# A change to a kernel

A Trainium2 kernel in Tile. Each change is traced through the code before it is run; then its result is given, and at the end why.

## The inputs

From the reference program:

~~~python
D_MODEL = 1024
BATCH = 1
SEQ = 512
DEPTH = 2
DA_HEADS = 4
DA_QK_DIM = 64
DA_V_DIM = 2 * DA_QK_DIM
DA_ROT_DIM = DA_QK_DIM // 4
ROPE_THETA = 500000.0
Q_BLOCK = 128
RET_HEADS = 4
RET_QK_DIM = 32
RET_V_DIM = 2 * RET_QK_DIM
RET_THETA = 10000.0
RET_CHUNK = 128
POOL_GROUPS = 4
POOL_DIM = 64
POOL_WINDOWS = (2, 4, 8, 16)
DA_WIDTH = DA_HEADS * DA_V_DIM
RET_WIDTH = RET_HEADS * RET_V_DIM
POOL_WIDTH = POOL_GROUPS * POOL_DIM
MIX_WIDTH = DA_WIDTH + RET_WIDTH + POOL_WIDTH
SPLIT_SIZES = (DA_HEADS * 2 * DA_QK_DIM, DA_HEADS * 2 * DA_QK_DIM, DA_WIDTH,
               RET_HEADS * RET_QK_DIM, RET_HEADS * RET_QK_DIM, RET_WIDTH, RET_WIDTH,
               POOL_WIDTH)
IN_WIDTH = 2560
D_FF = 2816
CONV_WIDTH = 3
EPS = 1e-6
N_META = 16
GRID_W = 64
GLA_HEADS = 4
GLA_DK = 64
GLA_DV = 128
GLA_KEY = GLA_HEADS * GLA_DK
GLA_VAL = GLA_HEADS * GLA_DV
GLA_RANK = 16
GLA_TAU = 16.0
CHUNK = 64
ATT_HEADS = 8
ATT_KV_HEADS = 2
HEAD_DIM = 64
ATT_Q = ATT_HEADS * HEAD_DIM
def setup_inputs(seed=0):
    out = dict(first_inputs(seed))
    for name, value in second_inputs(seed + 1).items():
        if name != "x":
            out[name + "_2"] = value
    return out
def setup_inputs(seed=0):
    import zlib
    import numpy as np
    out = dict(_drawn_inputs(seed))
    spreads = {}
    factors = {'meta_tokens_2': 3.312,
     'norm_gains_2': 4.562,
     'gla_b2_2': 5.688,
     'gla_gn_2': 8.0,
     'q_norm_2': 8.0,
     'k_norm_2': 8.0,
     'b_merge_2': 8.0,
     'final_norm_2': 2.731}
    for name, (base, spread) in spreads.items():
        noise = np.random.default_rng([zlib.crc32(name.encode()), seed]).standard_normal(out[name].shape)
        drawn = base * np.exp(spread * noise) if base else spread * noise
        out[name] = __import__('jax').numpy.asarray(drawn.astype(out[name].dtype))
    for name, factor in factors.items():
        out[name] = (out[name] * factor).astype(out[name].dtype)
    return out
~~~

## The kernel

This version passes the check below. Parts that the changes do not touch are left out, as marked.

~~~python
import math
from contextlib import ExitStack
import numpy as np
import concourse.bacc as bacc
import concourse.bass as bass
import concourse.tile as tile
from concourse import mybir
from concourse._compat import with_exitstack
from concourse.bass_utils import run_bass_kernel_spmd
F32 = mybir.dt.float32
F32R = mybir.dt.float32r
BF16 = mybir.dt.bfloat16
I32 = mybir.dt.int32
AF = mybir.ActivationFunctionType
ALU = mybir.AluOpType
AX = mybir.AxisListType
PSUM = bass.MemoryType.PSUM
D = 1024
NX = 512
NMETA = 16
T2 = NX + NMETA
NK = 8
DFF = 2816
NF = DFF // 128
L = 2
EPS = 1e-6
LAM_INIT = [0.8 - 0.6 * math.exp(-0.3 * l) for l in range(L)]
# ... lines 28 to 30 left out
SW16 = [(i + 16) % 32 for i in range(32)]
NSLOT = 63
FA = (1.5, 0.8), (1.5, 0.8)
FQ = 4.0, 4.0
LAG = 2
PO = ()
PR = 0
NO = 2
NR = 5
FRL = 1.5
FRN = 2.0
VG = 3
RG = 9
FG = (2.5, 1.0)
FR = 0.0
WB = {1024: {"raw": 3, "whi": 5, "wlo": 5}, 512: {"raw": 6, "sum": 4, "whi": 8, "wlo": 8}}
LEAD = 6
USES = {"p1": ("a",), "p2": ("b",), "p6": ("s2",), "p5": ("s1",), "p7": ("s3",), "p4": ("d",), "p3": ("s4",), "g": "ab", "u": "cd"}
ROUNDS = (8, 16, NF)
DIRECT = (0, 1), (3,)
ORD = "f A0 B0 C1 D1 f E2 F2 G3"
VQ = 1
UO = ((0, 1, 2, 3),) * 3 + ((3, 2, 1, 0),)
FD = (1.3, 1.3, 1.3, 1.3, 1.3, 1.3)
MID = 4
class Net:
    def __init__(self, ctx, tc, d):
        nc = self.nc = tc.nc
        self.tc = tc
        self.d = d
        self.n = 0
        self.xp = ctx.enter_context(tc.tile_pool(name="xp", bufs=1))
        self.cp = ctx.enter_context(tc.tile_pool(name="cp", bufs=1))
        self.sp = ctx.enter_context(tc.tile_pool(name="sp", bufs=NSLOT))
        self.mp = ctx.enter_context(tc.tile_pool(name="mp", bufs=24))
        self.qp = ctx.enter_context(tc.tile_pool(name="qp", bufs=8))
# ... lines 67 to 72 left out
        self.got = {}
        self.forms = None
        self.early = 3
        self.pinned = False
        self.last = {}
        self.cst = self.cp.tile([128, 144], F32, name="cst")
        self.v2 = self.cp.tile([128, 2 * V2 + 8], F32, name="v2")
        self.v1 = self.slot("v1")
        self.xt = [self.xp.tile([128, T2], F32, name=f"xt{k}") for k in range(NK)]
        nc.scalar.dma_start(self.v1[:, : 2 * V1], d["vec1"])
        nc.gpsimd.dma_start(self.cst, d["cst"])
        nc.scalar.dma_start(self.v2, d["vec2"])
        self.pre = []
# ... lines 86 to 89 left out
    def begin(self, srcs, T, g):
# ... lines 91 to 94 left out
        for k in range(0, NK, 2):
            for i, ((raw, _, _), s) in enumerate(zip(ws, srcs)):
                o = 128 * k % self.wu
                nc.sync.dma_start(raw[128 * k // self.wu][:, o : o + 256], s[:, 128 * k : 128 * k + 256])
                if i == 0:
                    nc.sync.dma_start(self.xt[k][:, :NX], self.d["x"][k])
            nc.sync.dma_start(self.xt[k + 1][:, :NX], self.d["x"][k + 1])
        for k in range(NK):
            nc.gpsimd.dma_start(self.xt[k][:, NX:T2], self.d["meta"][k])
# ... lines 104 to 116 left out
    def nm(self, s):
        self.n += 1
        return f"{s}_{self.n}"
    def slot(self, name, dt=F32):
        return self.sp.tile([128, T2], dt, tag="s", name=self.nm(name))
    def small(self, name, dt=F32):
        return self.mp.tile([128, 32], dt, tag="m", name=self.nm(name))
    def sq128(self, name):
        return self.qp.tile([128, 128], F32, tag="q", name=self.nm(name))
    def units(self, n):
        if n != self.wu:
            self.wstack.close()
            self.wu = n
            self.wp = self.wstack.enter_context(self.tc.tile_pool(name=f"wp{self.nm('u')}", bufs=1))
    def psum(self, block):
        if block == self.block:
            return
        self.pstack.close()
        self.block = block
        mk = lambda n, b: self.pstack.enter_context(self.tc.tile_pool(name=n, bufs=b, space=PSUM))
        if block == 1:
            self.psF, self.psA = mk("psF", 2), mk("psA", 4)
        else:
            self.psP = mk("psP", 3)
        self.psS = mk(f"psS{block}", 2)
    def P(self, name):
        return self.psP.tile([128, 2, 512], F32, tag="P", name=self.nm(name))
    def S(self, name):
        return self.psS.tile([128, 512], F32, tag="S", name=self.nm(name))
    def F(self, name):
        return self.psF.tile([128, 512], F32, tag="F", name=self.nm(name))
    def A(self, name):
        return self.psA.tile([128, 512], F32, tag="A", name=self.nm(name))
    @staticmethod
    def flat(p):
        return p.rearrange("p a b -> p (a b)")[:, 256 : 256 + T2]
    def fill(self, us):
        while us > 0:
            c = next(self.filler, None)
            if c is None:
                return
            us -= c
    def need(self, *keys):
        for k in keys:
            while k not in self.got:
                if next(self.filler, None) is None and k not in self.got:
                    raise KeyError(k)
        r = [self.got.pop(k) for k in keys]
        return r if len(r) > 1 else r[0]
    def drain(self):
        for _ in self.filler:
            pass
    def table(self, f, r):
        self.nc.scalar.activation(self.small("tab")[:1, :1], r[:1, :1], f, scale=0.0)
    def wload(self, src):
        if self.pre:
            return self.pre.pop(0)
        w = []
        for c in range(0, src.shape[-1], self.wu):
            n = min(self.wu, src.shape[-1] - c)
            raw, hi, lo = (self.wtile(t) for t in ("raw", "whi", "wlo"))
            self.nc.sync.dma_start(raw[:, :n], src[:, c : c + n])
            self.wsplit(raw, hi, lo, slice(0, n))
            w.append((hi, lo))
        return tuple(zip(*w))
    def wtiles(self):
        return tuple([self.wtile(t) for _ in range(1024 // self.wu)] for t in ("raw", "whi", "wlo"))
    def wtile(self, n):
        dt = F32 if n in ("raw", "sum") else F32R
        return self.wp.tile([128, self.wu], dt, tag=n, name=self.nm(n), bufs=WB[self.wu][n])
    def wcol(self, w, c, n):
        u, o = c // self.wu, c % self.wu
        return w[u][:, o : o + n]
    def wsplit(self, raw, hi, lo, c):
        h = self.nc.scalar.activation(hi[:, c], raw[:, c], AF.Copy)
        l = self.nc.vector.tensor_tensor(out=lo[:, c], in0=raw[:, c], in1=hi[:, c], op=ALU.subtract)
        return h, l
    def split(self, a, name):
        nc = self.nc
        T = a.shape[-1]
        h = self.slot(name + "h", F32R)
        l = self.slot(name + "l", F32R)
        nc.scalar.activation(h[:, :T], a, AF.Copy)
        nc.vector.tensor_tensor(out=l[:, :T], in0=a, in1=h[:, :T], op=ALU.subtract)
        return h, l
    def mm(self, *a, **k):
        i = self.nc.tensor.matmul(*a, **k)
        if self.pinned:
            self.tc.keep_in_program_order(i)
    def queue(self, key, i):
        if key in self.last:
            self.tc.add_manual_dep(
                i.ins, self.last[key], mybir.DependencyInfo(mybir.DependencyClass.NoSync, mybir.DependencyReason.DATA),
                reason="queue",
            )
        self.last[key] = i.ins.name
    def mm3(self, ps, w, wc, xs, T, first, last, M=128, halves=(0, 1)):
        wh, wl = w
        xh, xl = xs
        whole = T == NX and len(halves) == 2
        for i, (a, b) in enumerate(((wh, xh), (wh, xl), (wl, xh))):
            st, sp = first and i == 0, last and i == 2
# ... lines 219 to 229 left out
    def outs(self, n, T, name="g", tag=None):
        if self.block == 1:
            ps = [(tag or self.A)(name) for _ in range(n)]
            return [(p, p) for p in ps]
        ps = [self.P(name) for _ in range(n)]
        return [(p[:, 0, :], p[:, 0, :]) if T == NX else (p, self.flat(p)) for p in ps]
    def group(self, srcs, xs, T, ps, halves=((0, 1),), r=None):
        ws = [self.wload(c) for c in srcs]
        rb = None
        for hv in halves:
            for k in range(NK):
                for w, o in zip(ws, ps):
                    self.mm3(o[0], w, k * 128, xs[k], T, k == 0, k == NK - 1, halves=hv)
                if r is not None and hv is halves[-1] and k == MID:
                    rb = self.stats2(r, T)
        return rb
    def job(self, key, srcs, xs, T, evac, M=128):
        us = (6 * 0.113 if T == T2 else 3 * 0.216)
        res = []
        for i, src in enumerate(srcs):
            w = self.wload(src)
            p = self.outs(1, T, tag=self.block == 1 and self.F)[0]
            for k in range(NK):
                self.mm3(p[0], w, k * M, xs[k], T, k == 0, k == NK - 1, M)
                yield us
            res.append(evac(i, p[1]))
        self.got[key] = res[0] if len(res) == 1 else res
    def xsplit(self, k, g, c=slice(0, NX), dst=None):
        if g is None:
            return None
        nc = self.nc
        x = self.xt[k][:, c]
        h, l = dst or (self.slot("xh", F32R), self.slot("xl", F32R))
        nc.scalar.activation(h[:, c], x, AF.Copy, scale=g)
        nc.vector.scalar_tensor_tensor(out=l[:, c], in0=x, scalar=g, in1=h[:, c], op0=ALU.mult, op1=ALU.subtract)
        return h, l
    def sumsq(self, k, src, c):
        nc = self.nc
        if k == 0:
            if c.start == 0:
                self.acc = self.slot("acc")
            nc.scalar.activation(self.acc[:, c], src, AF.Square)
        else:
            sq = self.slot("sq")
            nc.scalar.activation(sq[:, c], src, AF.Square)
            nc.vector.tensor_tensor(out=self.acc[:, c], in0=self.acc[:, c], in1=sq[:, c], op=ALU.add)
    def finish(self, k, T, g):
        c = slice(0, T)
        r = self.xsplit(k, g(k), c)
        self.sumsq(k, self.xt[k][:, c], c)
        if self.forms is not None and NK // 2 <= k < NK // 2 + self.early:
            self.form(k - NK // 2, T, g)
        return r
    def form(self, k, T, g):
        nc = self.nc
        a, b = slice(0, T // 2), slice(T // 2, T)
        x1, x2 = self.xt[k], self.xt[k + NK // 2]
        g1, g2 = g(k), g(k + NK // 2)
        t, u, v = self.slot("tt"), self.slot("tu"), self.slot("tv")
        stt = lambda o, i, s, j: nc.vector.scalar_tensor_tensor(
            out=o, in0=i, scalar=s, in1=j, op0=ALU.mult, op1=ALU.subtract
        )
        nc.scalar.activation(t[:, a], x1[:, a], AF.Copy, scale=g1)
        stt(u[:, a], x1[:, b], g1, t[:, a])
        stt(v[:, a], x2[:, b], g2, u[:, a])
        nc.vector.tensor_tensor(out=u[:, b], in0=v[:, a], in1=t[:, a], op=ALU.subtract)
        stt(v[:, b], x2[:, a], g2, v[:, a])
        self.forms.append((self.split(u[:, :T], "fu"), self.split(v[:, :T], "fv")))
    def compact(self, sq, blocks, col, ps, off=0, stride=1):
        nc = self.nc
        w = col.shape[-1]
        for b in blocks:
            n = 128 if b < 4 else NMETA
            c = off + b * stride
            nc.tensor.matmul(ps[:n, c : c + w], lhsT=sq[:, b * 128 : b * 128 + n], rhs=col, start=True, stop=True)
    def rsqrt(self, ps, blocks, w, f=None, scale=None):
        nc = self.nc
        meta = 4 in blocks
        a0, n = w * blocks[0], w * (blocks[-1] + 1)
        m0 = 4 * w
        t = self.small("rs_t")
        if meta:
            nc.gpsimd.memset(t[:, m0:n], 1.0)
        parts = [(128, blocks[0], min(blocks[-1] + 1, 4))] + ([(NMETA, 4, 5)] if meta else [])
        for p, b0, b1 in parts:
            o, i = t[:p, w * b0 : w * b1], ps[:p, w * b0 : w * b1]
            if f is not None:
                ft = f[:p, b0:b1].unsqueeze(2).to_broadcast([p, b1 - b0, w])
                o3, i3 = (v.rearrange("p (b w) -> p b w", w=w) for v in (o, i))
                nc.vector.tensor_tensor(out=o3, in0=i3, in1=ft, op=ALU.mult)
                i = o
            if scale is None:
                nc.vector.tensor_scalar(out=o, in0=i, scalar1=EPS, scalar2=None, op0=ALU.add)
            else:
                nc.vector.tensor_scalar(out=o, in0=i, scalar1=scale, scalar2=EPS, op0=ALU.mult, op1=ALU.add)
        ty = self.small("rs_y")
        t, y, a, b = t[:, a0:n], ty[:, a0:n], self.small("rs_a")[:, a0:n], self.small("rs_b")[:, a0:n]
# ... lines 327 to 329 left out
        nc.vector.tensor_scalar(
            out=y.bitcast(I32), in0=a.bitcast(I32), scalar1=-1, scalar2=0x5F3759DF, op0=ALU.mult, op1=ALU.add
        )
        nc.vector.tensor_tensor(out=a, in0=y, in1=y, op=ALU.mult)
        nc.vector.tensor_tensor(out=a, in0=a, in1=t, op=ALU.mult)
        nc.vector.scalar_tensor_tensor(out=b, in0=a, scalar=-10.0 / 3, in1=a, op0=ALU.add, op1=ALU.mult)
        nc.vector.scalar_tensor_tensor(out=y, in0=b, scalar=5.0, in1=y, op0=ALU.add, op1=ALU.mult)
        nc.vector.scalar_tensor_tensor(out=a, in0=y, scalar=-0.5 * 0.375**3, in1=y, op0=ALU.mult, op1=ALU.mult)
        nc.vector.tensor_tensor(out=a, in0=a, in1=t, op=ALU.mult)
        i = nc.vector.scalar_tensor_tensor(out=y, in0=a, scalar=1.5 * 0.375, in1=y, op0=ALU.add, op1=ALU.mult)
        self.chain = i.ins.name
        return ty
# ... lines 342 to 354 left out
    def bc_ps(self, T):
        return self.S("bc") if T == NX else self.flat(self.P("bc"))
    def stats(self, T):
        ps = self.S("ssq")
        bl = range(4 if T == NX else 5)
        self.compact(self.acc, bl, self.c1024, ps)
        return self.rsqrt(ps, bl, 1)
    def stats2(self, r, T):
        rb = self.slot("rbc")
        for bl in (range(4),) if T == NX else (range(4), (4,)):
            bc = self.S("bc")
            t0 = 128 * bl[0]
            n = min(T - t0, NX)
            self.bcast(r, bl, bc, base=t0)
            self.nc.scalar.copy(rb[:, t0 : t0 + n], bc[:, :n])
        return rb
    def mul_r(self, ps, rb, name):
        T = ps.shape[-1]
        t = self.slot(name)
        self.nc.vector.tensor_tensor(out=t[:, :T], in0=ps, in1=rb[:, :T], op=ALU.mult)
        return t
    def rope(self, t, C, Sn, mask, T, name, pool=None):
        nc = self.nc
        s = self.slot(name + "s")
        nc.vector.stream_shuffle(out=s[:, :T], in_=t[:, :T], mask=mask)
        o = self.slot(name)
        (pool or nc.vector).tensor_tensor(out=o[:, :T], in0=t[:, :T], in1=C[:, :T], op=ALU.mult)
        nc.vector.tensor_tensor(out=s[:, :T], in0=s[:, :T], in1=Sn[:, :T], op=ALU.mult)
        nc.vector.tensor_tensor(out=o[:, :T], in0=o[:, :T], in1=s[:, :T], op=ALU.add)
        return o
    def load(self, name, src, n):
        t = self.slot(name)
        self.nc.gpsimd.dma_start(t[: src.shape[0], :n], src)
        return t
    def c1(self, l, off):
        return lambda k: self.v1[:, l * V1 + off + k : l * V1 + off + k + 1]
    def evac_y(self, m, ps, c, gcol, y=None):
        nc = self.nc
        y = y or self.slot("y")
        self.sumsq(m, ps, c)
        nc.scalar.activation(y[:, c], ps, AF.Copy, scale=gcol(m))
        return y
    def out1(self, srcs, ks, ins, ys, gcol, next_g, tn):
# ... lines 398 to 401 left out
        H = (slice(0, 256), slice(256, NX))
# ... lines 403 to 434 left out
    def mixer1(self, l, xs):
        nc, d = self.nc, self.d
        wi = d["w_in"]
        T = NX
        B4 = range(4)
        V = slice(0, NX)
# ... lines 441 to 482 left out
        def job_u1():
            w = self.wload(wi[l, 5])
            p = self.A("u1")
            for k in range(NK):
                self.mm3(p, w, k * 128, xs[k], T, k == 0, k == NK - 1)
                yield 0.65
            self.got["u1"] = p
        def evac_g(i, p):
            g = self.mul_r(p, rb, "gr")
            nc.scalar.activation(g[:, V], g[:, V], AF.Silu)
            return g
# ... lines 494 to 511 left out
        PE_ = lambda m: nc.gpsimd if m in PO else nc.vector
# ... lines 513 to 533 left out
        def jobs():
            yield from job_u1()
            yield from job_vr()
            for h in range(5):
                if h == VG:
                    yield from self.job("g", [wi[l, 2], wi[l, 3]], xs, T, evac_g)
                if h == VQ:
                    yield from job_vda()
                if h == 4:
                    break
                yield from self.job(("qk", h), [wi[l, 6 + 2 * h], wi[l, 7 + 2 * h]], xs, T, evac_qk)
# ... lines 545 to 572 left out
        def pool_out(i, pl):
            py = self.S("py")
            nc.tensor.matmul(py, lhsT=pw[:, 128 * i : 128 * i + 128], rhs=pl[:, V], start=True, stop=True)
            yp = self.slot("yp")
            nc.scalar.activation(yp[:, V], py, AF.Copy, scale=self.c1(l, 35)(i))
            return self.split(yp[:, V], "op")
# ... lines 579 to 644 left out
        def ret_gate():
            gs = self.need("g")
            for i, os in enumerate(o_ret):
                nc.vector.tensor_tensor(out=os[:, V], in0=os[:, V], in1=gs[i][:, V], op=ALU.mult)
                o_ret[i] = mixl[4 + i] = self.split(os[:, V], "ore")
        mbf = self.cp.tile([128, 128], BF16, name=self.nm("mbf"), tag="mbf")
        ibf = self.cp.tile([128, 128], BF16, name=self.nm("ibf"), tag="ibf")
# ... lines 652 to 674 left out
        worder = [6, 7, 4, 5, 0, 1, 2, 3]
        def s1(h, i):
            if i == UO[h][0]:
                qk[h] = self.need(("qk", h))
# ... lines 679 to 693 left out
        def sB(h, i, st, scs):
# ... lines 695 to 712 left out
            return p[0]
        def s2(h, i, p):
            n = 128 * (i + 1)
            tr = self.S("dtr")
            for j in range(i + 1):
                nc.tensor.transpose(tr[:, 128 * j : 128 * j + 128], p[:, 128 * j : 128 * j + 128], self.ident)
            return tr
        def sD(h, i, tr):
            n = 128 * (i + 1)
            at = self.slot("dat")
            nc.scalar.copy(at[:, :n], tr[:, :n])
            return at
        od = {}
        def s3(h, i, at):
            if i == UO[h][0]:
                od[h] = self.S("od"), self.small("dss")
            o, ss = od[h]
            c = slice(128 * i, 128 * i + 128)
            for j in range(i + 1):
                nc.tensor.matmul(
                    o[:, c], lhsT=at[:, 128 * j : 128 * j + 128], rhs=vda[j][:, 128 * h : 128 * h + 128],
                    start=j == 0, stop=j == i,
                )
        def s4(h, i):
            o, ss = od[h]
            sq = self.sq128("dsq")
# ... lines 739 to 752 left out
        def fin2(os):
            tr = self.S("dto")
            for b in B4:
                c = slice(128 * b, 128 * b + 128)
                nc.tensor.transpose(tr[:, c], os[:, c], self.ident)
            h, l = self.slot("odh", F32R), self.slot("odl", F32R)
            g = nlam[:, 1:2]
            nc.scalar.activation(h[:, V], tr, AF.Copy, scale=g)
            nc.vector.scalar_tensor_tensor(
                out=l[:, V], in0=tr, scalar=g, in1=h[:, V], op0=ALU.mult, op1=ALU.subtract
            )
            o_da.append((h, l))
        mixl = {6: o_pool[0], 7: o_pool[1]}
        wouts = {}
        def wo_group(ms, tag):
            p = self.outs(len(ms), T, "wo", tag)
            w = [self.wload(d["w_out"][l, m]) for m in ms]
            wouts[ms] = (p, w)
            for n, k in enumerate(worder[:7]):
                while len(o_da) <= k if k < 4 else k not in mixl:
                    yield 1e9
                src = o_da[k] if k < 4 else mixl[k]
                for j in range(len(ms)):
                    self.mm3(p[j][0], w[j], 128 * k, src, T, n == 0, False)
                    yield 0.65
        def tail_jobs(t):
            yield from t
            yield from wo_group((0, 1), self.F)
        self.filler = tail_jobs(self.filler)
        q4 = []
        N = 16
# ... lines 784 to 816 left out
        for _ in wo_group((2, 3), self.A):
# ... lines 818 to 835 left out
    def mlp1(self, l, xs, next_g, tn):
        nc, d = self.nc, self.d
        V = slice(0, NX)
# ... lines 839 to 842 left out
        def conv(m):
            cs = []
            for c, u in zip((m, m + NF), pend[m]):
                o = self.slot("cc")
                nc.scalar.activation(o[:, V], u[:, 16:T2], AF.Identity, scale=w2(c), bias=cb(c))
                for s, w in ((15, w1), (14, w0)):
                    nc.vector.scalar_tensor_tensor(
                        out=o[:, V], in0=u[:, s : s + NX], scalar=w(c), in1=o[:, V], op0=ALU.mult, op1=ALU.add
                    )
                cs.append(o)
            nc.scalar.activation(cs[0][:, V], cs[0][:, V], AF.Gelu_apprx_tanh)
            nc.vector.tensor_tensor(out=cs[1][:, V], in0=cs[0][:, V], in1=cs[1][:, V], op=ALU.mult)
            acts.append(self.split(cs[1][:, V], "ca"))
        self.psum(1)
        for m in range(NF):
            if m == 0:
                p4 = self.outs(4, NX, "up")
                p2 = self.outs(2, NX, "up", self.F)
                r = self.stats(NX)
                src = [up[l, i // 2 + NF * (i % 2)] for i in range(6)]
                self.group(src[:4], xs, NX, p4, halves=((0,), (1,)))
                self.group(src[4:5], xs, NX, p2[:1])
                rb = self.group(src[5:], xs, NX, p2[1:], r=r)
            if m < 3:
                ps = (p4 + p2)[2 * m : 2 * m + 2]
            else:
                ps = self.outs(2, NX, "up")
# ... lines 870 to 872 left out
            for p in ps:
                u = self.slot("cu")
                nc.gpsimd.memset(u[:, 14:16], 0.0)
                nc.vector.tensor_tensor(out=u[:, 16:T2], in0=p[1], in1=rb[:, V], op=ALU.mult)
                us.append(u)
# ... lines 878 to 883 left out
        gcol = self.c1(l, 24)
        srcs = lambda m: d["w_down"][l, m]
        for m in range(NK - 1):
            p = self.outs(1, NX, "dn")[0]
            self.down(srcs(m), acts, NX, p)
            ys.append(self.evac_y(m, p[1], V, gcol))
        return self.out1(
            [[srcs(NK - 1)]], [(0, 128 * k, k) for k in range(NF)], acts, ys, gcol, next_g, tn
        )
    def down(self, src, acts, T, p):
        n = len(acts)
        for k in range(n):
            if 128 * k % self.wu == 0:
                w = self.wload(src[:, 128 * k : min(128 * k + self.wu, 128 * n)])
            self.mm3(p[0], w, 128 * k % self.wu, acts[k], T, k == 0, k == n - 1)
    def c2(self, l, off):
        return lambda k: self.v2[:, l * V2 + off + k : l * V2 + off + k + 1]
    def parts_of(self, gsrc, usrc):
        nc = self.nc
        t = {}
        def get(n):
            if n in t:
                return t[n]
            if n in "abcd":
                h = slice(512 * (n in "bd"), 512 * (n in "bd") + 512)
                t[n] = self.wtile("raw")
                self.queue("raw", nc.sync.dma_start(t[n], (gsrc if n in "ab" else usrc)[:, h]))
            else:
                i, j = {"s1": "cd", "s2": ("s1", "a"), "s3": "ac", "s4": ("b", "s2")}[n]
                i, j = get(i), get(j)
                t[n] = self.wtile("sum")
                op = ALU.add if n == "s1" else ALU.subtract
                self.queue("sum", nc.vector.tensor_tensor(out=t[n], in0=i, in1=j, op=op))
            return t[n]
        def parts(n):
            h, l = self.wtile("whi"), self.wtile("wlo")
            ih, il = self.wsplit(get(n), h, l, slice(0, 512))
            self.queue("whi", ih)
            self.queue("wlo", il)
            return h, l
        return parts
    def prod(self, o, w, xs, c, first):
        for k in range(NK // 2):
            l = slice(128 * k, 128 * k + 128)
            for i, (a, b) in enumerate(((0, 0), (0, 1), (1, 0))):
                self.mm(
                    o, lhsT=w[a][:, l], rhs=xs[k][b][:, c], start=first and k == 0 and i == 0,
                    stop=k == NK // 2 - 1 and i == 2, skip_group_check=not first,
                )
    def whole(self, i, xs, T, rb, act):
        ps = {}
        def one(o):
            def go(w, kd):
                p = self.outs(1, T, "gu")[0]
                w = tuple(zip(*w))
                for k in range(NK):
                    self.mm3(p[0], w, k * 128, xs[k], T, k == 0, k == NK - 1)
                ps[o] = self.mul_r(p[1], rb, "fg") if o == "g" else p[1]
                if o == "u":
                    act(i, ps["g"], ps["u"], False)
            return go
        return {"g": one("g"), "u": one("u")}
    def strassen(self, i, xs, T, rb, act):
        nc = self.nc
        h = T // 2
        a, b = slice(0, h), slice(h, T)
        x1, x2 = xs[: NK // 2], xs[NK // 2 :]
        f1, f2 = zip(*self.forms)
        s, u = self.slot("fg"), self.slot("fu")
        tt = lambda o, i, j, op: nc.vector.tensor_tensor(out=o, in0=i, in1=j, op=op)
        bank = lambda kd, n: self.P(n)[:, 0, :h] if kd == "P" else self.S(n)[:, :h]
        ps = {}
        def p1(w, kd):
            Y = ps["Y"] = bank(kd, "y")
            self.prod(Y, w[0], x1, a, True)
            nc.scalar.copy(s[:, a], Y)
        def p2(w, kd):
            X = bank(kd, "x")
            self.prod(X, w[0], x2, a, True)
            tt(s[:, a], X, s[:, a], ALU.add)
        def p6(w, kd):
            self.prod(ps["Y"], w[0], f2, a, False)
            nc.scalar.copy(s[:, b], ps["Y"])
        def p5(w, kd):
            Z = ps["Z"] = bank(kd, "z")
            self.prod(Z, w[0], f1, a, True)
        def p7(w, kd):
            self.prod(ps["Y"], w[0], f1, b, False)
            nc.scalar.copy(u[:, b], ps["Y"])
            tt(u[:, b], ps["Z"], u[:, b], ALU.add)
        def p4(w, kd):
            self.prod(ps["Y"], w[0], f2, b, False)
            nc.scalar.copy(u[:, a], ps["Y"])
        def p3(w, kd):
            self.prod(ps["Z"], w[0], x2, b, False)
            tt(s[:, b], ps["Z"], s[:, b], ALU.add)
            act(i, s, u[:, :T], True)
        return {"p1": p1, "p2": p2, "p6": p6, "p5": p5, "p7": p7, "p4": p4, "p3": p3}
    @staticmethod
    def product_order(kinds):
        LAT = 24
        need = {"p6": ("p1",), "p5": ("p1",), "p7": ("p6", "p5"), "p4": ("p7",), "p3": ("p7",), "p2": ("p1",)}
        takes = {"p1": "PS", "p5": "SP", "p2": "SP", "g": "P", "u": "P"}
        frees = {"p4": "p1", "p3": "p5", "p2": "p2", "g": "g", "u": "u"}
        left = [(m, o) for m, kd in enumerate(kinds) for o in (("p1", "p2", "p6", "p5", "p7", "p4", "p3") if kd == "7" else ("g", "u"))]
        end, out, t = {}, [], 0
        pool, has = {"P": [0] * 3, "S": [0] * 2}, {}
        inf = 10**9
        while left:
            first = left[0][0]
            best = None
            for m, o in left:
                if m > first + 1:
                    break
                if any((m, d) not in end for d in need.get(o, ())):
                    continue
                at = max([t] + [end[m, d] + (0 if (d, o) in (("p1", "p2"), ("p1", "p5"), ("p5", "p7")) else LAT) for d in need.get(o, ())])
                kd = None
                if o in takes:
                    at, _, kd = min((max(at, min(pool[q])), j, q) for j, q in enumerate(takes[o]))
                    if at >= inf:
                        continue
                if best is None or at < best[0]:
                    best = (at, m, o, kd)
            at, m, o, kd = best
            t = at + (48 if o in ("g", "u") else 12)
            end[m, o] = t
            left.remove((m, o))
            if kd:
                j = pool[kd].index(min(pool[kd]))
                pool[kd][j] = inf
                has[m, o] = kd, j
            if o in frees:
                q, j = has[m, frees[o]]
                pool[q][j] = t + LAT
            out.append((m, o, kd))
        return out
    def ffn2(self, l, f, xs, g, next_g, out=None):
        nc, d = self.nc, self.d
        T = NX if (l, f) == (L - 1, 1) else T2
# ... lines 1024 to 1030 left out
        if (l, f) == (0, 0):
            r = self.stats(T)
            for n in (3,) + (1,) * (NR - 3):
                ps = self.outs(n, T, "gu")
                o = len(done)
                last = o + n == NR
                hv = ((0,), (1,)) if n > 1 else ((0, 1),)
                rb = self.group(srcs[o : o + n], xs, T, ps, halves=hv, r=r if last else None)
                for p in ps:
                    if last:
                        done.append(self.mul_r(p[1], rb, "fg")[:, :T])
                        continue
                    t = self.slot("gur")
                    nc.scalar.copy(t[:, :T], p[1])
                    done.append(t[:, :T])
                for _ in range(2 * (n > 1) + (n == 1 and not last)):
                    self.form(len(self.forms), T, g)
        def act(i, s, u, scale):
            if scale:
                nc.vector.tensor_tensor(out=s[:, :T], in0=s[:, :T], in1=rb[:, :T], op=ALU.mult)
            nc.scalar.activation(s[:, :T], s[:, :T], AF.Silu)
            nc.vector.tensor_tensor(out=s[:, :T], in0=s[:, :T], in1=u, op=ALU.mult)
            acts[i] = self.split(s[:, :T], "fa")
        new = []
        seven = lambda m: not (m in DIRECT[bool(done)] or done[2 * m : 2 * m + 2])
        def forms(n=NK // 2):
            for _ in range(min(n, NK // 2 - len(self.forms))):
                self.form(len(self.forms), T, g)
        ahead = [2 * m for m in range(2)] if not done else [4, 0, 2]
        m0 = 0
        for m1 in ROUNDS:
            ms = list(range(m0, m1))
            if ahead and not done:
                po = self.outs(3, T, "gu")
                r = self.stats(T)
                rb = self.group(srcs[:3], xs, T, po, r=r)
                done_ = [p[1] for p in po]
            for o in ahead:
                ps = (done or done_)[o : o + 2]
                if len(ps) == 1:
                    p = self.outs(1, T, "gu")
                    self.group([srcs[o + 1]], xs, T, p)
                    ps = ps + [p[0][1]]
                gt = ps[0] if o == 4 else self.mul_r(ps[0], rb, "fg")
                if not done:
                    act(o // 2, gt, ps[1], False)
                forms(1 + (o == 0) - (o == 4))
                if done:
                    act(o // 2, gt, ps[1], False)
                ms = ms[1:]
            if ahead:
                self.last["wlo"] = self.last["sum"] = self.chain
            ahead = ()
            forms()
            self.pinned = True
            get, w, do = {}, {}, {}
            order = self.product_order(["7" if seven(m) else "2" for m in ms])
            for n in range(len(order) + LEAD):
                if n < len(order):
                    i, o, _ = order[n]
                    if i not in get:
                        get[i] = self.parts_of(srcs[2 * ms[i]], srcs[2 * ms[i] + 1])
                    w[i, o] = [get[i](p) for p in USES[o]]
                if n >= LEAD:
                    i, o, kd = order[n - LEAD]
                    m = ms[i]
                    if i not in do:
                        f = self.strassen if seven(m) else self.whole
                        do[i] = f(m - m0, xs, T, rb, act)
                    do[i][o](w.pop((i, o)), kd)
            self.pinned = False
            fin = m1 == NF
            if fin:
                self.forms, self.early = self.next_forms, 2
            dsrc = lambda i: dw[i][:, 128 * m0 : 128 * m1]
            for i in range(NK - 2 if fin and out is not None else NK):
                p = self.outs(1, T, "dn")[0]
                self.down(dsrc(i), acts, T, p)
# ... lines 1109 to 1112 left out
                )
                nc.vector.tensor_tensor(out=xv, in0=t[:, :T], in1=xv, op=ALU.add)
                if fin:
                    new.append(self.finish(i, T, next_g))
            if fin and out is not None:
                self.ending(out, [self.wload(dsrc(i)) for i in (NK - 2, NK - 1)], acts, rb)
            acts.clear()
            m0 = m1
        return new
    def ending(self, out, ws, acts, rf):
        nc = self.nc
        ps = [[self.outs(1, NX, "dn")[0][0] for _ in ws], [self.outs(1, NX, "dn")[0][0], self.S("dl")]]
        n = len(acts)
        bcs = []
        for hf in range(2):
            c = slice(256 * hf, 256 * hf + 256)
            bl = (2 * hf, 2 * hf + 1)
            for m, p, w in zip((NK - 2, NK - 1), ps[hf], ws):
# ... lines 1131 to 1136 left out
                )
                nc.vector.tensor_tensor(out=xv, in0=t[:, c], in1=xv, op=ALU.add)
                self.sumsq(m, xv, c)
            pss = self.S("ssq")
            self.compact(self.acc, bl, self.c1024, pss)
            bc = self.S("bc")
            self.bcast(self.rsqrt(pss, bl, 1), bl, bc)
# ... lines 1144 to 1148 left out
    def finals(self, out, rb, c):
        nc = self.nc
        for k in range(NK):
            y = self.slot("fy")
            nc.vector.scalar_tensor_tensor(
                out=y[:, c], in0=self.xt[k][:, c], scalar=self.v2[:, 2 * V2 + k : 2 * V2 + k + 1],
                in1=rb[:, c], op0=ALU.mult, op1=ALU.mult,
            )
            (nc.sync if k % 2 else nc.scalar).dma_start(out[k][:, c], y[:, c])
    def mixer2(self, l, xs, next_g):
        nc, d = self.nc, self.d
        last = l == L - 1
        T = T2
        TO = NX if last else T2
        B5 = range(5)
        BO = range(4 if last else 5)
        self.psum(2)
        w2 = d["w_in2"]
        PERM = lambda b: (128, b * 128) if b < 4 else (NMETA, NX)
# ... lines 1168 to 1182 left out
        def to_tok(t, blocks):
            p = self.P("tt")
            for b in blocks:
                n, t0 = PERM(b)
                o = p[:, 0, t0 : t0 + 128] if b < 4 else p[:n, 1, :128]
                nc.tensor.transpose(o, t[:, t0 : t0 + n], self.ident)
            return p
        va = [self.slot("va") for _ in range(4)]
        vam = self.slot("vam")
        def evac_t(name):
            return lambda i, p: self.mul_r(p, rb, name)
        def evac_raw(i, p):
            t = self.slot("qx")
            nc.scalar.copy(t, p)
            return t
        def evac_lr(i, p):
            lr = self.slot("lr")
            nc.vector.tensor_tensor(out=lr[:32], in0=p[:32], in1=rb[:32], op=ALU.mult)
            nc.gpsimd.memset(lr[32:33, :], 1.0)
            return lr
        def put_v(h, t):
            p = to_tok(t, B5)
            for b in range(4):
                nc.scalar.copy(va[b][:, 128 * h : 128 * h + 128], p[:, 0, 128 * b : 128 * b + 128])
            nc.scalar.copy(vam[:NMETA, 128 * h : 128 * h + 128], p[:NMETA, 1, :128])
        def gate(i, m):
            g = self.need(("g", i, m))
            nc.scalar.activation(g[:, :TO], g[:, :TO], AF.Sigmoid, bias=self.c2(l, 32 + 8 * i)(m))
            return g
# ... lines 1212 to 1243 left out
        def qk_norm(t, name):
            sq = self.slot("qsq")
            nc.scalar.activation(sq, t, AF.Square)
            vs = self.S("qva")
            self.compact(sq, B5, self.hm64, vs, 0, 2)
            rv = self.rsqrt(vs, B5, 2, r2)
            for p, b0, b1 in ((128, 0, 4), (NMETA, 4, 5)):
                o = rv[:p, 2 * b0 : 2 * b1].rearrange("p (b w) -> p b w", w=2)
                nc.vector.tensor_tensor(
                    out=o, in0=o, in1=r[:p, b0:b1].unsqueeze(2).to_broadcast([p, b1 - b0, 2]), op=ALU.mult
                )
            return rv
        def q_ready(j, t):
            rv = qk_norm(t, "q")
            sc = self.small("qsc")
            nc.vector.tensor_scalar(out=sc[:, 0:8], in0=rv[:, 0:8], scalar1=0.125, scalar2=None, op0=ALU.mult)
            nc.vector.tensor_scalar(out=sc[:, 8:16], in0=rv[:, 0:8], scalar1=-0.125, scalar2=None, op0=ALU.mult)
            q = self.rope(t, qc, qs, SW16, T, "qxr")
            if not last:
                bc = self.S("bcm")
                self.bcast(rv, (4,), bc, heads=2, base=NX)
                nc.vector.tensor_tensor(out=mq32[:, 16 * j : 16 * j + 16], in0=q[:, NX:T2], in1=bc[:, :NMETA], op=ALU.mult)
            return q, sc
# ... lines 1267 to 1298 left out
        def q_stack(q):
            res = []
            for hf in range(2):
                a, o = slice(64 * hf, 64 * hf + 64), slice(64 - 64 * hf, 128 - 64 * hf)
                s = self.slot("qst", F32R)
                nc.scalar.activation(s[a], q[a], AF.Copy)
                nc.vector.tensor_tensor(out=s[o], in0=q[a], in1=s[a], op=ALU.subtract)
                res.append(s)
            return res
        def s1(sc, terms):
            for jj, kc in ((0, slice(0, 256)), (1, slice(256, T2))):
                o = sc[:, 0, 256:512] if jj == 0 else sc[:, 1, 0 : T2 - 256]
                ops = [(q, kk) for q, hf in terms for kk in kst[hf]]
                for i, (q, kk) in enumerate(ops):
                    nc.tensor.matmul(o, lhsT=q, rhs=kk[:, kc], start=i == 0, stop=i == len(ops) - 1)
        def softmax(sc, scale, nscale):
            st = self.small("st")
            f = self.flat(sc)
            nc.vector.reduce_max(out=st[:, 0:1], in_=f, axis=AX.X)
            nc.vector.tensor_scalar(out=st[:, 1:2], in0=st[:, 0:1], scalar1=nscale, scalar2=None, op0=ALU.mult)
            p = self.slot("pp")
            nc.scalar.activation(p, f, AF.Exp, scale=scale, bias=st[:, 1:2], accum_out=st[:, 2:3])
            nc.vector.reciprocal(out=st[:, 3:4], in_=st[:, 2:3])
            nc.vector.tensor_scalar_mul(p, p, st[:, 3:4])
            return sc, p
        def s2(sc, p):
            tr = self.S("ptr")
            for b in range(4):
                nc.tensor.transpose(tr[:, 128 * b : 128 * b + 128], p[:, 128 * b : 128 * b + 128], self.ident)
            trm = sc[:NMETA, 1, 384:512]
            nc.tensor.transpose(trm, p[:, NX:T2], self.ident)
            pt, ptm = self.slot("pt"), self.sq128("ptm")
            nc.scalar.copy(pt[:, :NX], tr)
            nc.scalar.copy(ptm[:NMETA, :], trm)
            return pt, ptm
        def s3(o, ptp, n=128):
            for b in range(5):
                for hf in range(2):
                    a = slice(64 * hf, 64 * hf + 64)
                    pt, ptm = ptp[hf]
                    c = slice(0, 128) if n == 128 else a
                    lh = vb[:, 128 * b + 64 * hf : 128 * b + 64 * hf + 64] if b < 4 else vbm[:NMETA, a]
                    rh = pt[:, 128 * b + c.start : 128 * b + c.stop] if b < 4 else ptm[:NMETA, c]
                    nc.tensor.matmul(o[a], lhsT=lh, rhs=rh, start=b == 0, stop=b == 4)
        o_b = []
        def evac_o(j, o):
            h, lo = self.slot("obh", F32R), self.slot("obl", F32R)
            nc.scalar.activation(h[:, :NX], o, AF.Copy)
            nc.vector.tensor_tensor(out=lo[:, :NX], in0=o, in1=h[:, :NX], op=ALU.subtract)
            o_b.append((h, lo))
# ... lines 1349 to 1351 left out
        N = len(units)
# ... lines 1353 to 1408 left out
        gt, ab = [], []
# ... lines 1410 to 1432 left out
        def v_of(b, h):
            return va[b][:, 128 * h : 128 * h + 128] if b < 4 else vam[:NMETA, 128 * h : 128 * h + 128]
        qd, kd, sm = {}, {}, {}
        seqs = [[4, 0, 1, 2, 3], [3, 2, 1, 0] if last else [3, 2, 1, 0, 4]]
        def g1(f, dr):
            ap = self.P("ga")
            af = ap.rearrange("p a b -> p (a b)")
# ... lines 1440 to 1461 left out
            return f, dr, em
        def g2(f, dr, em):
            bl = sorted(seqs[dr][:-1])
            tk, tkm = self.slot("kt"), None
# ... lines 1466 to 1515 left out
        for b in BO:
# ... lines 1517 to 1528 left out
            for dr in range(2):
                A = self.slot("A")
# ... lines 1531 to 1619 left out
    def final(self, out):
        self.finals(out, self.stats2(self.stats(NX), NX), slice(0, NX))
ALL = ("m1", 0), ("f1", 0), ("m1", 1), ("f1", 1), ("f2", 0, 0), ("m2", 0), ("f2", 0, 1), ("f2", 1, 0), ("m2", 1), ("f2", 1, 1), ("end",)
# ... lines 1623 to 1666 left out
def fcol(v):
    return np.ascontiguousarray(np.asarray(v).reshape(-1, 128).T)
def chunks(w):
    *b, K, M = w.shape
    nb = len(b)
    w = w.reshape(*b, K // 128, 128, M // 128, 128)
    w = w.transpose(*range(nb), nb + 2, nb + 1, nb, nb + 3)
    return np.ascontiguousarray(w.reshape(*b, M // 128, 128, K))
def constants():
# ... lines 1676 to 1688 left out
    def table(rot, width, theta, reps):
        inv = f(theta) ** (-np.arange(0, rot, 2, dtype=f) / f(rot))
        ang = (pos[:, None] * inv[None, :].astype(f)).astype(f)
        cs, sn = np.cos(ang).astype(f).T, np.sin(ang).astype(f).T
        h = rot // 2
        C = np.ones((width, NX), f)
        S = np.zeros((width, NX), f)
        C[:h], C[h:rot] = cs, cs
        S[:h], S[h:rot] = -sn, sn
        return np.stack([np.tile(C, (reps, 1)), np.tile(S, (reps, 1))])
# ... lines 1699 to 1716 left out
    colp = np.tile(np.arange(64), NX // 64).astype(f)
    C = np.ones((64, T2), f)
    S = np.zeros((64, T2), f)
# ... lines 1720 to 1724 left out
    c["rope_ax"] = np.stack([np.tile(C, (2, 1)), np.tile(S, (2, 1))])
# ... lines 1726 to 1810 left out
def kernel(**inputs):
    arrays = layout(inputs)
    nc = bacc.Bacc("TRN2", target_bir_lowering=False, num_devices=1)
    d = {
        n: nc.dram_tensor(n, v.shape, mybir.dt.from_np(v.dtype), kind="ExternalInput").ap()
        for n, v in arrays.items()
    }
    out = nc.dram_tensor("out", (NK, 128, NX), F32, kind="ExternalOutput").ap()
# ... lines 1819 to 1825 left out
~~~

## The check

Each version is built for the chip and then run in the instruction-level simulator with its race detector on. The run must end, and the outputs must be finite and agree with the reference within bounds. A version can fail by a data race, a semaphore race, a deadlock, NaN or inf, wrong values, a read of memory that it has not written, or a refusal by the build. The simulator fills memory that was never written with NaN and refuses most reads of bytes that still belong to an earlier tile. Tile gives a tile its slot at its first write; tiles of one tag take their slots in the order in which the code first writes them, while other ready work may be reordered; a deadlock over slots is found when the kernel is built. The race detector takes semaphore waits and drains, with what follows from them, as order. Queue order serves between TensorE's matmuls and transposes, except in the row-tile case below; on another engine it does not order a compute instruction's write after an earlier compute instruction's read, whatever the distance. It also counts as data races, when nothing orders them, two engines on one PSUM bank and 32-partition quadrant, reads included; two matmuls from different row tiles of one tiling mode into one bank and quadrant; and two Pool instructions in which different Q7 cores both read or both write the same 16 partitions, the cores being counted from each operand's start partition. A wait on an engine's compute instruction covers its earlier compute instructions. Most reads of SBUF or PSUM bytes last written under another tensor's name are refused, padding included.

## Change 1, to the kernel above

~~~diff
--- before.py
+++ after.py
@@ -43,9 +43,10 @@
 RG = 9
 FG = (2.5, 1.0)
 FR = 0.0
-WB = {1024: {"raw": 3, "whi": 5, "wlo": 5}, 512: {"raw": 6, "sum": 4, "whi": 8, "wlo": 8}}
+WB = {1024: {"raw": 3, "whi": 5, "wlo": 5}, 512: {"raw": 6, "sum": 3, "acc": 3, "whi": 7, "wlo": 7}}
 LEAD = 6
-USES = {"p1": ("a",), "p2": ("b",), "p6": ("s2",), "p5": ("s1",), "p7": ("s3",), "p4": ("d",), "p3": ("s4",), "g": "ab", "u": "cd"}
+AHEAD = 3
+USES = {"p1": ("a",), "p2": ("b",), "p6": ("t2",), "p5": ("t1",), "p7": ("t4",), "p4": ("d",), "p3": ("t3",), "g": "ab", "u": "cd"}
 ROUNDS = (8, 16, NF)
 DIRECT = (0, 1), (3,)
 ORD = "f A0 B0 C1 D1 f E2 F2 G3"
@@ -182,7 +183,7 @@
     def wtiles(self):
         return tuple([self.wtile(t) for _ in range(1024 // self.wu)] for t in ("raw", "whi", "wlo"))
     def wtile(self, n):
-        dt = F32 if n in ("raw", "sum") else F32R
+        dt = F32 if n in ("raw", "sum", "acc") else F32R
         return self.wp.tile([128, self.wu], dt, tag=n, name=self.nm(n), bufs=WB[self.wu][n])
     def wcol(self, w, c, n):
         u, o = c // self.wu, c % self.wu
@@ -286,15 +287,18 @@
         x1, x2 = self.xt[k], self.xt[k + NK // 2]
         g1, g2 = g(k), g(k + NK // 2)
         t, u, v = self.slot("tt"), self.slot("tu"), self.slot("tv")
-        stt = lambda o, i, s, j: nc.vector.scalar_tensor_tensor(
-            out=o, in0=i, scalar=s, in1=j, op0=ALU.mult, op1=ALU.subtract
+        stt = lambda o, i, s, j, op=ALU.subtract: nc.vector.scalar_tensor_tensor(
+            out=o, in0=i, scalar=s, in1=j, op0=ALU.mult, op1=op
         )
-        nc.scalar.activation(t[:, a], x1[:, a], AF.Copy, scale=g1)
-        stt(u[:, a], x1[:, b], g1, t[:, a])
-        stt(v[:, a], x2[:, b], g2, u[:, a])
-        nc.vector.tensor_tensor(out=u[:, b], in0=v[:, a], in1=t[:, a], op=ALU.subtract)
+        nc.scalar.activation(t[:, a], x1[:, b], AF.Copy, scale=g1)
+        stt(u[:, a], x1[:, a], g1, t[:, a])
+        stt(u[:, b], x2[:, b], g2, t[:, a])
+        stt(v[:, a], x1[:, a], g1, u[:, b], ALU.add)
         stt(v[:, b], x2[:, a], g2, v[:, a])
-        self.forms.append((self.split(u[:, :T], "fu"), self.split(v[:, :T], "fv")))
+        h, l = self.slot("fvh", F32R), self.slot("fvl", F32R)
+        nc.scalar.activation(h[:, :T], v[:, :T], AF.Copy, scale=-1.0)
+        stt(l[:, :T], v[:, :T], -1.0, h[:, :T])
+        self.forms.append((self.split(u[:, :T], "fu"), (h, l)))
     def compact(self, sq, blocks, col, ps, off=0, stride=1):
         nc = self.nc
         w = col.shape[-1]
@@ -901,19 +905,23 @@
     def parts_of(self, gsrc, usrc):
         nc = self.nc
         t = {}
+        src = {n: (gsrc if n in "ab" else usrc)[:, 512 * (n in "bd") : 512 * (n in "bd") + 512] for n in "abcd"}
+        of = {"t1": "cd", "t2": ("t1", "a"), "t3": ("t2", "b")}
+        def ahead(n):
+            if n in of:
+                for x in of[n]:
+                    ahead(x)
+            elif n not in t:
+                t[n] = self.wtile("acc" if n == "t4" else "raw")
+                self.queue("raw", nc.sync.dma_start(t[n], src["a" if n == "t4" else n]))
+                if n == "t4":
+                    nc.gpsimd.dma_start(t[n], src["c"], accum_op=ALU.add)
         def get(n):
-            if n in t:
-                return t[n]
-            if n in "abcd":
-                h = slice(512 * (n in "bd"), 512 * (n in "bd") + 512)
-                t[n] = self.wtile("raw")
-                self.queue("raw", nc.sync.dma_start(t[n], (gsrc if n in "ab" else usrc)[:, h]))
-            else:
-                i, j = {"s1": "cd", "s2": ("s1", "a"), "s3": "ac", "s4": ("b", "s2")}[n]
-                i, j = get(i), get(j)
+            ahead(n)
+            if n not in t:
+                i, j = (get(x) for x in of[n])
                 t[n] = self.wtile("sum")
-                op = ALU.add if n == "s1" else ALU.subtract
-                self.queue("sum", nc.vector.tensor_tensor(out=t[n], in0=i, in1=j, op=op))
+                self.queue("sum", nc.vector.tensor_tensor(out=t[n], in0=i, in1=j, op=ALU.add))
             return t[n]
         def parts(n):
             h, l = self.wtile("whi"), self.wtile("wlo")
@@ -921,7 +929,7 @@
             self.queue("whi", ih)
             self.queue("wlo", il)
             return h, l
-        return parts
+        return parts, ahead
     def prod(self, o, w, xs, c, first):
         for k in range(NK // 2):
             l = slice(128 * k, 128 * k + 128)
@@ -1049,7 +1057,10 @@
             if scale:
                 nc.vector.tensor_tensor(out=s[:, :T], in0=s[:, :T], in1=rb[:, :T], op=ALU.mult)
             nc.scalar.activation(s[:, :T], s[:, :T], AF.Silu)
-            nc.vector.tensor_tensor(out=s[:, :T], in0=s[:, :T], in1=u, op=ALU.mult)
+            if scale:
+                nc.vector.scalar_tensor_tensor(out=s[:, :T], in0=u, scalar=-1.0, in1=s[:, :T], op0=ALU.mult, op1=ALU.mult)
+            else:
+                nc.vector.tensor_tensor(out=s[:, :T], in0=s[:, :T], in1=u, op=ALU.mult)
             acts[i] = self.split(s[:, :T], "fa")
         new = []
         seven = lambda m: not (m in DIRECT[bool(done)] or done[2 * m : 2 * m + 2])
@@ -1085,12 +1096,16 @@
             self.pinned = True
             get, w, do = {}, {}, {}
             order = self.product_order(["7" if seven(m) else "2" for m in ms])
-            for n in range(len(order) + LEAD):
-                if n < len(order):
-                    i, o, _ = order[n]
+            for n in range(-AHEAD, len(order) + LEAD):
+                if n + AHEAD < len(order):
+                    i, o, _ = order[n + AHEAD]
                     if i not in get:
                         get[i] = self.parts_of(srcs[2 * ms[i]], srcs[2 * ms[i] + 1])
-                    w[i, o] = [get[i](p) for p in USES[o]]
+                    for p in USES[o]:
+                        get[i][1](p)
+                if 0 <= n < len(order):
+                    i, o, _ = order[n]
+                    w[i, o] = [get[i][0](p) for p in USES[o]]
                 if n >= LEAD:
                     i, o, kd = order[n - LEAD]
                     m = ms[i]
~~~

### Trace

1. The hunks, in order.
- `WB[512]`: "sum" 4 to 3, new tag "acc" with 3 slots, "whi" and "wlo" 8 to 7; `AHEAD = 3`; `USES` renamed to t1..t4.
- `wtile`: "acc" is F32.
- `form`: new formulas for t, u, v; two slots "fvh", "fvl" hold the split of −v.
- `parts_of`: new `ahead`, which issues loads early; t4 is a sync DMA of a plus a gpsimd accumulate DMA of c into an "acc" tile; all sums become adds.
- `act`: with `scale`, multiplies by −u.
- `ffn2` loop: starts at −3; loads run 3 entries before the splits, 9 before the products.

2. Algebra. With gains included, P = x1[a], Q = x1[b], R = x2[a], S = x2[b]. Wanted: s_a = aP+bR, s_b = aQ+bS, u_a = cP+dR, u_b = cQ+dS.
New form: t = Q; u_a = P−Q; u_b = S−Q; v_a = P+S−Q; v_b = R−P−S+Q. So f1[a] = P−Q, f1[b] = S−Q, f2[a] = Q−P−S, f2[b] = P+S−Q−R.
Weights: t1 = c+d, t2 = a+c+d, t3 = a+b+c+d, t4 = a+c.
- p1: Y = aP. p2: s_a = aP+bR, as wanted.
- p6: Y = aP+(a+c+d)(Q−P−S) = a(Q−S)+(c+d)(Q−P−S).
- p5: Z = (c+d)(P−Q), so Y+Z = a(Q−S)−(c+d)S.
- p3: Z gains (a+b+c+d)S; s_b = aQ+bS, as wanted.
- p7: Y gains (a+c)(S−Q). Y+Z = −dS−cQ = −u_b. `need` puts p3 after p7, so Z is still the p5 value here.
- p4: Y after p7 = −dS−cQ−(c+d)(P−Q) = dQ−dS−cP−dP. Adding d(P+S−Q−R) gives −cP−dR = −u_a.
The printed `strassen` lines thus leave −u. Only `act(i, s, u[:, :T], True)` passes `scale`, and that branch negates; `whole` and the direct calls pass False. The signs agree. Part of `strassen` is left out.

3. Writers before readers in `form`. `t[:, a]` is written by the activation, `u[:, b]` before `stt(v[:, a], x1[:, a], g1, u[:, b], ALU.add)`, `v[:, a]` before `v[:, b]`. Both halves are T/2 wide. `h[:, :T]` is written by ScalarE before `l = −v − h` reads it, the same tensor operand kinds as `xsplit`. Slot count per form stays 3 + 4 = 7 of tag "s".

4. Space of the weight pool at 512 columns, 2048 bytes a slot per partition. Old: 6+4+8+8 = 26 slots. New: 6+3+3+7+7 = 26 slots, 53248 bytes both times.

5. The accumulate DMA. The Trainium skill, page "DMA: Bandwidth & Descriptors", gives per-element accumulate to GpSimd only, which is where it is issued; F32 on both sides, SBUF destination. The page warns that an accumulate must wait for the earlier DMA's semaphore. Both DMAs name the tile `t[n]` as destination, so Tile tracks the second after the first, and the split's read after both. The tile is fully written (128 × 512) by the plain load first.

6. Product order, by hand. For two "7" chunks, `product_order` gives: p1₀ (ends 12), p2₀ (24), p5₀ (36), p6₀ (48), p1₁ (60), p2₁ (72), p7₀ (84), p5₁ (96), p6₁ (108), p4₀, p3₀ (132), p7₁, then p1₂, p2₂, with p4₁, p3₁ near them.
Raw loads issued by `ahead`, by entry: 0: a0; 1: b0; 2: c0, d0; 4: a1; 5: b1; 7: c1, d1; 12: a2; 13: b2.
Last readers, by entry: a0 at 3 (t2), c0 at 2 (t1; t4 now reads DRAM), d0 at 9 (p4₀), b0 at 10 (t3), a1 and c1 by 8.

7. Can "raw" (6 slots) deadlock? Loads are chained in order by `queue("raw")`. A load waits for a slot; a slot frees when earlier splits and sums run. Those depend on earlier loads, so the ahead distance adds no data dependence. The test is the number of tiles live when a load is first needed.
At entry 7: b0, d0, a1, b1 are held, c1 and d1 are needed: a0 and c0 are free since entry 3. Total 6, which fits.
At entry 12: chunk 0 is done; b1, d1, a2 live, then b2: 4. Running on, at t = 144 after p7₁: p1₂ at 144, p2₂ at 156, then p4₁ at 168 (listed first on the tie), p3₁, p5₂. So c2, d2 arrive with only a2, b2 held: 4.
The worst case is two long-lived tiles of chunk m plus four of chunk m+1, since `m > first + 1` breaks: 6. The old code held a and c longer (s3 at p7), so its peak was 8 minus nothing freed at entry 7? There p7₀ is entry 6, so a0 and c0 were also free; the peak was 6, matching the constant.
The t4 load shares the "raw" chain. It is issued three entries early, behind which raw loads follow: t4₀ (entry 6) precedes c1, d1. It needs an "acc" slot; one per chunk, freed by its own split, 3 slots, so the slot of t4 of chunk m−3 is long free.

8. Can an early load block the sync queue? A load for entry n+3 may sit on the queue waiting for a slot freed by a split of entry ≤ n+2, whose loads are earlier in the chain. c1, d1 need a0, c0 freed at entry 3, loaded earlier. Tile schedules the instruction once the slot is free, so no cycle forms from these lines.

9. "sum" with 3 slots. t1 is written at p5 (or p6) and dies after both; t2 lives from p6 to p3; t3 lives only in p3. Entries: 2: t1₀; 3: t2₀ (t1₀ then dies); 7: t1₁; 8: t2₁, live t2₀, t1₁, t2₁ = 3; t1₁ dies; 10: t3₀, live t2₀, t2₁, t3₀ = 3. It fits. A bad case is p6 before p5 in chunk m+1 with p3 of chunk m between: t2ₘ, t1, t2, t3ₘ = 4. In the traced order p5₁ (84) precedes p6₁, and p5₂ follows p3₁ with p6₂ adjacent: p1₂ ends 156, so p6₂ is ready at 180. At t = 180 p3₁ goes first; at 192 p6₂ is listed before p5₂ and wins the tie. Then t1₂ stays until p5₂, at 204, directly after. Chunk 1 is finished by then, so live is 2. Later trips were not all run; the pattern leaves adjacent p6, p5.

10. "whi", "wlo" with 7 slots. Splits are written in chain order and consumed by pinned matmuls in the same order; a "2" entry needs 2 tiles at once. A split waits for a product LEAD entries back, whose PSUM bank is freed by ScalarE and VectorE copies. At iteration n, entries n−6..n are live: 7 tiles for "7" entries, exactly the count; with "g" or "u" more, where the split merely waits, as it did with 8. `wload` users in 512 mode hold up to 2 tiles per source; a group of three holds 6, and `ending` holds up to 2 × 2. `begin` and `mixer2` are partly left out; printed uses stay at or below 7.

11. Weighing. The algebra closes, space is unchanged, slot peaks meet the new counts exactly without exceeding them. The riskiest new access is `nc.gpsimd.dma_start(t[n], src["c"], accum_op=ALU.add)`, ordered by sharing the tile `t[n]` with the preceding load. The remaining risk is a slot deadlock on "sum" or "whi" in an untraced order. The version is expected to pass.

Verdict before the run: it passes the check (chance of passing: 66 in 100).

### Result

The version deadlocked.

~~~text
DeadlockException: Deadlock detected!
Tile sum_2172_11550 (needed by I-11551, InstTensorTensor from kernel.py::924) is waiting for a slot of tag 'sum' of pool 'wpu_1967' (bufs=3); all of that tag's slots are held by sum_2143_11397, sum_2163_11502, sum_2164_11504.
Tile raw_2204_11830 (needed by I-11833, InstDMACopy from kernel.py::179) is waiting for a slot of tag 'raw' of pool 'wpu_1967' (bufs=6); all of that tag's slots are held by raw_2116_11271, raw_2146_11421, raw_2150_11443, raw_2193_11736, raw_2196_11766, raw_2201_11800.
If the tiles on a line above must be live at the same time, raise bufs= for their tag or give some of them another tag.
  line 1834, in kernel: with tile.TileContext(nc) as tc:
~~~

## Trying a fix

sum_2163 and sum_2164 are t1 and t2, taken in one `get("t2")`: p6 preceded p5. sum_2143 is the older chunk's t2; sum_2172 its t3. Likely the round is kinds 2,7,7,7,7: at t = 348 p6 of the last chunk wins the tie over p5; p4 and p3 of the chunk before follow at 360 and 372, then p5. So t3 is asked for while both t2 and the new t1 live: four tiles, step 9's bad case, against the change's "sum": 3. The raw line follows: raw_2116 awaits t3. A repair must supply a fourth "sum" slot. "acc" can give one: t4 lives only until p7's split, and `m > first + 1` limits overlap to two chunks.

~~~diff
--- before.py
+++ after.py
@@ -44,5 +44,5 @@
 FG = (2.5, 1.0)
 FR = 0.0
-WB = {1024: {"raw": 3, "whi": 5, "wlo": 5}, 512: {"raw": 6, "sum": 3, "acc": 3, "whi": 7, "wlo": 7}}
+WB = {1024: {"raw": 3, "whi": 5, "wlo": 5}, 512: {"raw": 6, "sum": 4, "acc": 2, "whi": 7, "wlo": 7}}
 LEAD = 6
 AHEAD = 3
~~~

Four "sum" slots cover t1 and t2 of two chunks, and t2, t3 beside t1, t2; t3 never meets its own chunk's t1. Two "acc" slots cover two overlapping chunks. The pool keeps 26 slots, 53248 bytes. "raw" peaks at six in the recounted orders, exactly its count. Remaining risks are the seven "whi" and "wlo" slots in the 2-kind entries, and the accumulate DMA and values, which the deadlock kept from running. Passing is likely. Chance of passing: 82 in 100.

The patched version passed the check.

The run confirms that the slots 4 for "sum" and 2 for "acc" suffice in every round built, and that the accumulate DMA and the values pass; the patched version was not run on a chip. The patch cures the fault for the check, within the same 26 slots. It gives up the change's cut of "sum" and one of three "acc" slots. The kinds 2,7,7,7,7 agree with the printed `ahead` and `DIRECT` lines for the first round of `ffn2` (0, 0), if `done` starts empty in the left-out lines and then takes its five entries. The try's "must" is too strong: an order that always takes p5 before p6 would also keep "sum" within three slots.

## Why change 1 failed

The deciding rule is the check's: tiles of one tag are first written in the order in which the code writes them. Here `self.queue("sum", ...)` and `self.queue("whi", ih)` chain the sums and the splits as well. The older chunk's t2 waits for t3, which reads it. The new t1 is freed only by the split of p5, which is chained behind the split of p3, the reader of t3. The new t2 is freed only by its own t3, written later still. So none of the three held slots can free before the fourth is given.

The original kernel met the same order with s2, s1, s2 and s4, and `"sum": 4` protected it.

On a chip. The build stops while the instructions are being ordered, so no program exists and nothing reaches a chip.

The trace in hindsight. Step 9 named the bad case, then set it aside with "Later trips were not all run; the pattern leaves adjacent p6, p5". That assumed a repeating order. Over "7" chunks only, six more entries after p5₂ (p1₃, p7₂, p2₃, p6₃, p4₂, p3₂) reach it. The old constant `"sum": 4` also pointed to a peak of four.

Steps 6 and 9 put p5₁ before p6₁. At t = 84, p6₁ is ready (60 + 24) and is listed first, so it wins the tie under `at < best[0]`. The two entries swap, and the peak there stays 3. Step 7 likewise puts p5₂ directly after p3₁, where p6₂ comes first, as step 9 found. Step 2's remark that part of `strassen` is left out is false: the function is printed whole. Step 10's wait is one entry short: with seven slots and one tile an entry, a split takes the slot of the product seven entries back, while `LEAD` is 6.

No step formed the real `kinds`: the first round of `ffn2` (0, 0) is one "2" and four "7", and it reaches the bad case at its last chunk. Step 11's claim that peaks meet the counts is false for "sum". Its other worry, the accumulate DMA, passed in the patched version.

To carry over. When a change lowers a tag's `bufs` and the tiles' lifetimes follow a computed order such as `product_order`, run that order over every chunk of every kind of real round, ties included, and count the live tiles at each first write.
